# A change to a kernel

A Trainium2 kernel in raw Bass. Each change is traced through the code before it is run; then its result is given, and at the end why.

## The inputs

From the reference program:

~~~python
D_MODEL = 1024
BATCH = 1
SEQ = 1024
DEPTH = 1
N_META = 16
GRID_W = 64
BRANCH_W = D_MODEL // 2
D_MIX = 3 * BRANCH_W
NORM_EPS = 1e-6
NA_HD = 64
NA_HEADS = BRANCH_W // NA_HD
WIN_R = 8
WIN_C = 16
GLA_HEADS = 4
GLA_DV = BRANCH_W // GLA_HEADS
GLA_DK = GLA_DV // 2
GLA_KW = GLA_HEADS * GLA_DK
GLA_LR = 16
GLA_NORMALIZER = 16.0
GLA_CHUNK = 64
GLA_NORM_EPS = 1e-5
RW_N = 64
RW_HEADS = BRANCH_W // RW_N
RW_W_LORA = 64
RW_A_LORA = 64
RW_V_LORA = 32
RW_GN_EPS = 64e-5
CONV_W = 3
NA_COLS = 4 * BRANCH_W
GLA_COLS = 2 * GLA_KW + 2 * BRANCH_W + 2 * GLA_LR
RW_SHIFT_COLS = 3 * BRANCH_W + 2 * RW_W_LORA + 2 * RW_A_LORA
RW_COLS = RW_SHIFT_COLS + BRANCH_W
P_IN = NA_COLS + GLA_COLS + RW_COLS
_first_inputs = first_inputs
_narrow_inputs = first_inputs
DEPTH_2 = 2
N_MIXERS = 2
HEAD_DIM = 64
N_Q_HEADS = D_MODEL // HEAD_DIM
N_KV_HEADS = N_Q_HEADS // 4
GQA_GROUP = N_Q_HEADS // N_KV_HEADS
WINDOW = 128
BLOCK = 128
ROT_DIM = HEAD_DIM // 4
ROPE_THETA = 500000.0
def setup_inputs(seed=0):
    out = dict(first_inputs(seed))
    for name, value in second_inputs(seed + 1).items():
        if name != "x":
            out[name + "_2"] = value
    return out
def setup_inputs(seed=0):
    import zlib
    import numpy as np
    out = dict(_drawn_inputs(seed))
    spreads = {}
    factors = {'attn_sink_2': 64.0, 'lru_b_rgate_2': 55.421, 'lru_b_igate_2': 33.595}
    for name, (base, spread) in spreads.items():
        noise = np.random.default_rng([zlib.crc32(name.encode()), seed]).standard_normal(out[name].shape)
        drawn = base * np.exp(spread * noise) if base else spread * noise
        out[name] = __import__('jax').numpy.asarray(drawn.astype(out[name].dtype))
    for name, factor in factors.items():
        out[name] = (out[name] * factor).astype(out[name].dtype)
    return out
~~~

## The kernel

This version passes the check below. Parts that the changes do not touch are left out, as marked.

~~~python
from contextlib import ExitStack, contextmanager
import numpy as np
import concourse.bass as bass
from concourse import mybir
F32 = mybir.dt.float32
I32 = mybir.dt.int32
U32 = mybir.dt.uint32
ALU = mybir.AluOpType
ACT = mybir.ActivationFunctionType
AX = mybir.AxisListType
P = 128
D = 1024
KD = D // P
SEQ = 1024
META = 16
CH = 64
X0 = CH
M0 = X0 - META
COLS = X0 + SEQ
NT = SEQ // P
NC = SEQ // CH
# ... lines 22 to 43 left out
        self.sem, self.n = sem, 0
    def up(self, by=1):
        self.n += by
        return self.sem, by
    def now(self):
        return self.sem, self.n
# ... lines 50 to 80 left out
def beside(ap, step, at=1):
# ... lines 82 to 91 left out
    gp, done = k.nc.gpsimd, k.constants_done
# ... lines 93 to 100 left out
        gp.affine_select(out=ap, in_=ap, compare_op=ALU.is_ge, fill=0.0, base=base, pattern=[[col, cols]],
                         channel_multiplier=part).then_inc(*done.up())
# ... lines 103 to 122 left out
        at = slice(QUARTER * q, QUARTER * q + NE)
# ... lines 124 to 219 left out
def attention_branch(k, c, ps, io, hnT, mix, sb):
    nc = k.nc
    with stage(k, sb) as st:
# ... lines 223 to 254 left out
        projected, copied, sig, gated = st.sem("projected"), st.sem("copied"), st.sem("gate_sigmoid"), st.sem("gated")
# ... lines 256 to 268 left out
        at = {}
# ... lines 270 to 273 left out
        def taken(s):
            by_vector = kind_of[s] == G
            return (gated if by_vector else copied).sem, sum((x == G) == by_vector for x in kind_of[:s + 1])
# ... lines 277 to 417 left out
        def fill_tensor(pe, t, part):
# ... lines 419 to 426 left out
            elif lo < 48:
# ... lines 428 to 491 left out
        def span_scalar(ac, kind, p, j):
# ... lines 493 to 501 left out
            elif kind == K:
# ... lines 503 to 527 left out
            x.then_inc(*copied.up())
# ... lines 529 to 643 left out
def keep_masks(st, gp, done):
    keep = st.sb("keep", [P, 2, COLS])
    gp.memset(keep[:, :, :], 1.0).then_inc(*done.up())
    gp.wait_ge(*done.now())
    for d, at in ((0, 0), (1, CH - 1)):
        gp.memset(keep[:, d, :].rearrange("p (c t) -> p c t", t=CH)[:, :, at:at + 1], 0.0).then_inc(*done.up())
    return keep
def chunk_sums(ve, out, x, keep, d):
    if d == 0:
        return [ve.tensor_tensor_scan(out[:, :], keep[:, 0, :], x[:, :], 0.0, ALU.mult, ALU.add)]
    back = slice(COLS - 1, X0 - 1, -1)
# ... lines 655 to 661 left out
def by_chunk(ap):
    return ap.rearrange("p (c t) -> p c t", t=CH)
def gla_branch(k, c, ps, io, hnT, mix, sb):
    nc = k.nc
    with stage(k, sb) as st:
        PAIRS, GROUPS = 2, NC // RB
# ... lines 668 to 670 left out
        gd, up = st.sb("gla_gd", [48, COLS]), st.sb("gla_up", [48, 2 * P])
# ... lines 672 to 674 left out
        lw, cum, tmp, qe, ke = ([st.sb(f"gla_{n}{d}", [P, COLS]) for d in range(2)]
# ... lines 676 to 678 left out
        S = [st.sb(f"gla_state{d}", [P, NC + 2, P]) for d in range(2)]
# ... lines 680 to 685 left out
        grown, ended = st.sem("grown"), st.sem("ended")
# ... lines 687 to 927 left out
        def log_scalar(ac, p, d):
            ac.wait_ge(lowered.sem, 2 * p + d + 1)
            s = slice(M0, COLS)
# ... lines 931 to 933 left out
        def grow_scalar(ac, p, d):
            ac.wait_ge(summed.sem, 3 * p + 1 + 2 * d)
            ends, out = by_chunk(cum[d][:, :]), dec[p][d]
# ... lines 937 to 941 left out
            ac.activation(lw[d][:, :], cum[d][:, :], ACT.Exp, scale=-1.0 / 16).then_inc(*grown.up())
            ac.wait_ge(*ended.now())
            ac.activation(cum[d][:, :], cum[d][:, :], ACT.Exp, scale=1.0 / 16).then_inc(*grown.up())
# ... lines 945 to 1020 left out
        def lower_vector(ve, p, d):
            s = slice(M0, COLS)
# ... lines 1023 to 1025 left out
        def sums_vector(ve, p, d):
            s = slice(M0, COLS)
# ... lines 1028 to 1033 left out
        def key_vector(ve, p, j):
            col, n = SPANS[j]
            ready(ve, "k", p, j, 0)
            for d in range(2):
                ve.wait_ge(grown.sem, 4 * p + 2 * d + 1)
                ve.tensor_tensor(ke[d][:, col:col + n], bank("k", p, j, 0)[:, 0:n], lw[d][:, col:col + n],
                                 ALU.mult).then_inc(*done("k", p, j, 0))
        def query_vector(ve, p, j):
            col, n = SEQ_SPANS[j]
            ready(ve, "q", p, j, 0)
            for d in range(2):
                ve.wait_ge(grown.sem, 4 * p + 2 * d + 2)
# ... lines 1046 to 1060 left out
        def chain_vector(ve, p):
            ve.wait_ge(*decayed.now())
            for i in range(NC - 1):
                for d, old, new in ((0, 1 + i, 2 + i), (1, NC - i, NC - 1 - i)):
                    if i:
                        ve.wait_ge(chain.sem, 30 * p + 2 * i + d - 1)
                    ve.scalar_tensor_tensor(S[d][:, new, :], S[d][:, old, :], dec[p][d][:, old:old + 1], S[d][:, new, :],
# ... lines 1068 to 1080 left out
        def norm_vector(ve, p):
            for j in range(2):
                for h in range(2):
                    s = slice(512 * j, 512 * j + 512)
                    ve.wait_ge(rooted.sem, 4 * p + 2 * j + h + 1)
                    ve.wait_ge(*emptied_by("gate", p, j, h))
                    ve.tensor_tensor(tmp[h][:, s], tmp[h][:, s], gate[:, h, s], ALU.mult).then_inc(*scaled.up())
                    ve.wait_ge(*scaled.now())
                    ve.wait_ge(*o_copied.now())
                    ve.scalar_tensor_tensor(o[:, h, s], o[:, h, s], ng[:, 0:1], tmp[h][:, s], ALU.mult,
                                            ALU.mult).then_inc(*normed.up())
        def vector(ve):
# ... lines 1093 to 1129 left out
            norm_vector(ve, 0)
# ... lines 1131 to 1140 left out
            norm_vector(ve, 1)
# ... lines 1142 to 1149 left out
def rwkv_branch(k, c, ps, io, hnT, mix, sb):
    nc = k.nc
    with stage(k, sb) as st:
        PAIRS, GROUPS, FULL = 4, 5, 4
        wb, ahead = k.first + [st.sb("w_block2", [P, KD, P])], [t.now() for t in k.first_in]
        full = lambda name, n=COLS: st.sb("rw_" + name, [P, n])
        r, v, twd, ad = full("r"), full("v"), full("decay_in"), full("alpha_in")
        KB = [st.sb(f"rw_kb{d}", [P, NC + 1, P]) for d in range(2)]
        SLOTS = NC + 1 + FULL
        ar = st.sb("rw_ar", [P, 2, SLOTS, P])
        AR, ar_eye = ([ar[:, 1 - d, s, :] for d in range(2)] for s in (slice(0, NC + 1), slice(NC + 1, SLOTS)))
        gate, bonus, y = full("gate", SEQ), full("bonus", SEQ), full("y", SEQ)
        LANE, ZEROS = 7680, FULL * CH
        work = [st.sb(f"rw_lane{u}", [P, LANE + ZEROS]) for u in range(2)]
# ... lines 1164 to 1168 left out
        S, eps = st.sb("rw_state", [P, 2, CH]), st.sb("rw_eps", [P, 1])
# ... lines 1170 to 1173 left out
        s0 = slice(M0, COLS)
        g, small_in, small_done = st.sem("rw_setup"), st.sem("rw_small_in"), st.sem("rw_small_done")
        w_in = [st.sem(f"rw_w_in{i}") for i in range(3)]
        projected, copied, mixed_in, ranked, lora, tanhed = (st.sem(n) for n in (
            "projected", "raw_copied", "convolved", "low_rank", "lora", "tanhed"))
        padded, summed, excluded, grown, first_grown, ended, alpha_k, alpha_meta = (st.sem(n) for n in (
            "padded", "summed", "excluded", "grown", "first_grown", "ended", "alpha_k", "alpha_meta"))
        squared, totalled, capped, rooted, keyed, scaled_r, built = (st.sem(n) for n in (
            "squared", "totalled", "capped", "rooted", "keyed", "scaled_r", "kb_ar_built"))
        mixed_k, bonus_in, bonused, bonus_out, sig, gated = (st.sem(n) for n in (
            "mixed_k", "bonus_in", "bonus_summed", "bonus_out", "sigmoid", "gated"))
        scored, masked, p0_first, p0_made, inv_masked, eyed = (st.sem(n) for n in (
            "scored", "masked", "inv_first", "inv_made", "inv_masked", "eyed"))
        a_turned, a_copied, kb_turned, kb_copied, v_turned, v_copied = (st.sem(n) for n in (
            "a_turned", "a_copied", "kb_turned", "kb_copied", "v_turned", "v_copied"))
        m_made, m_copied, m5_second, mt_made, mt_copied, mt_second = (st.sem(n) for n in (
            "m_made", "m_copied", "m5_second", "mt_made", "mt_copied", "mt_second"))
        pair_made, pair_ready, tt_made, tt_added = (st.sem(n) for n in ("pair_made", "pair_ready", "tt_made", "tt_added"))
        akv_made, akv_copied, uw_made, uw_copied, uw_second = (st.sem(n) for n in (
            "akv_made", "akv_copied", "uw_made", "uw_copied", "uw_second"))
        qp_made, ds_made, qp_ready, ds_ready = (st.sem(n) for n in ("qp_made", "ds_made", "qp_ready", "ds_ready"))
        stepped, state, y_added = st.sem("stepped"), st.sem("state"), st.sem("y_added")
        n_sum, n_cent, n_sq, n_var, n_root, n_chain, n_done = (st.sem(n) for n in (
            "gn_sum", "gn_centred", "gn_squared", "gn_var", "gn_root", "gn_chain", "gn_done"))
        mix_out = st.sem("mix_out")
        out_in, out_made, out_copied = st.sem("out_in"), st.sem("out_made"), st.sem("out_copied")
        class Lane:
            def __init__(self, G):
                t, n = work[G % 2], 1 if G % GROUPS == 0 else FULL
                self.G, self.n, self.p, self.q = G, n, G // GROUPS, G % GROUPS
                self.first = [0, 0] if self.q == 0 else [1 + FULL * (self.q - 1), 1 + NC - FULL * self.q]
                self.F = FULL * self.p + self.q - 1
                self.bank = ps[3 * (G % 2):3 * (G % 2) + 3]
                self.SC = t[:, 0:4 * n * P].rearrange("p (d h c t) -> p d h c t", d=2, h=2, t=P)
                self.KBT = t[:, 2048:2048 + 4 * n * CH].rearrange("p (h d c t) -> p h d c t", d=2, h=2, t=CH)
                self.VU = t[:, 3072:3072 + 4 * n * CH].rearrange("p (d h c t) -> p d h c t", d=2, h=2, t=CH)
                part = lambda i: t[:, 4096 + 512 * i:4096 + 512 * i + 2 * n * CH]
                tall = lambda i: part(i).rearrange("p (h c t) -> p h c t", h=2, t=CH)
                flat = lambda i: part(i).rearrange("p (d c t) -> p d c t", d=2, t=CH)
                self.M, self.MT = (tall(0), tall(1)), (None, tall(4), tall(5), tall(4), tall(5))
                self.TT, self.AKV, self.aT, self.W = tall(2), tall(3), tall(6), tall(0)
                self.Q, self.P1, self.ds = flat(4), flat(5), flat(3)
                self.part = part
            def tall(self, i):
                return self.bank[i][:, 0:2 * self.n * CH].rearrange("p (h c t) -> p h c t", h=2, t=CH)
            def flat(self, i):
                return self.bank[i][:, 0:2 * self.n * CH].rearrange("p (d c t) -> p d c t", d=2, t=CH)
            def wide(self, i):
                return self.bank[i][:, 0:self.n * P].rearrange("p (c x t) -> p c x t", x=2, t=CH)
            def r_and_kbt(self, rows, d, h, i):
                return beside(self.SC[rows, d, h, i, sr], 2048 + ((2 * h + d) * self.n + i) * CH - (((2 * d + h) * self.n + i) * P + CH))
            def tt_to_mt(self, e):
                return 512 * (0, 2, 3, 2, 3)[e]
            def tt_and_mt(self, rows, e, h, i):
                return beside(self.TT[rows, h, i, :], self.tt_to_mt(e))
            def akv_and_a(self, rows, h, i):
                return beside(self.AKV[rows, h, i, :], 3 * 512)
            def u_and_w(self, rows, d, h):
                return beside(self.VU[rows, d, h], 1024 - 2 * d * self.n * CH, 2)
            def units(self):
                return [(h, i) for i in range(self.n) for h in range(2)]
            def cols(self, d):
                return slice(self.first[d], self.first[d] + self.n)
        K_ = lambda d: HALF[d]
        B_ = lambda d: HALF[1 - d]
        slot_k = lambda d: slice(CH * d, CH * d + CH)
        slot_b = lambda d: slice(CH - CH * d, 2 * CH - CH * d)
        sa, sr = slice(0, CH), slice(CH, 2 * CH)
        def temps(p):
            z, x = work[p % 2], work[1 - p % 2]
            return ([z[:, COLS * i:COLS * i + COLS] for i in range(4)], z[:, 4 * COLS:5 * COLS + 2], x[:, 0:COLS + 2],
# ... lines 1245 to 1251 stand in the diff
        def copies_done(p, block):
            return 6 + 9 * p + 3 * block + 3
        def states(G, i):
            return 33 * (G // GROUPS) + (1 if G % GROUPS == 0 else 8 * (G % GROUPS - 1) + 2 * i + 3)
        def setup_gpsimd(gp):
            def select(ap, n, base, col, part):
                gp.wait_ge(*g.now())
                gp.affine_select(out=ap, in_=ap, compare_op=ALU.is_ge, fill=0.0, base=base, pattern=[[col, n]],
                                 channel_multiplier=part).then_inc(*g.up())
            for t in work:
                gp.memset(t[:, LANE:LANE + ZEROS], 0.0).then_inc(*g.up())
            for t in (*m_sc, *m_inv, eye):
                gp.memset(t[:, :], 1.0).then_inc(*g.up())
            for i, h in enumerate(HALF):
                for d, sign in ((0, 1), (1, -1)):
                    select(m_sc[d][h, sa], CH, -1, sign, -sign)
                    select(m_sc[d][h, sr], CH, 0, sign, -sign)
                select(m_inv[0][h, :], CH, -1, -1, 1)
                select(m_inv[1][h, :], CH, -1, -1 if i else 1, 1 if i else -1)
                select(eye[h, :], CH, 0, 1, -1)
                select(eye[h, :], CH, 0, -1, 1)
            gp.wait_ge(*g.now())
            gp.memset(eps[:, :], 64e-5).then_inc(*g.up())
            gp.memset(ar[:, :, NC + 1:SLOTS, :], 0.0).then_inc(*g.up())
            gp.wait_ge(*g.now())
            for d in range(2):
                gp.tensor_tensor(ar_eye[d][:, :, sr], ar_eye[d][:, :, sr],
                                 eye[:, :].unsqueeze(1).broadcast_to([P, FULL, CH]), ALU.add).then_inc(*g.up())
            for t in (r, v):
                gp.memset(t[:, 0:M0], 0.0).then_inc(*g.up())
            for t in KB:
                gp.memset(t[:, 0, :], 0.0).then_inc(*g.up())
        def prepare_gpsimd(gp, p):
            if p:
                gp.wait_ge(*eyed.now())
            (excl0, _, excl1, _), raw_z, raw_x, (kx, kk, _), tmp = temps(p)
            edges = [raw_z[:, M0:M0 + 1], raw_z[:, COLS + 1:COLS + 2], excl0[:, 0:M0], excl1[:, 0:M0],
                     raw_x[:, M0:M0 + 1], raw_x[:, COLS + 1:COLS + 2], kx[:, 0:M0], kk[:, 0:M0]]
            if p:
                gp.wait_ge(ds_made.sem, GROUPS * p - 1)
            for t in edges[0:4 if p else 8]:
                gp.memset(t, 0.0).then_inc(*padded.up())
            for d, excl in enumerate((excl0, excl1)):
                gp.wait_ge(summed.sem, 3 * p + 1 + 2 * d)
                gp.tensor_tensor(excl, temps(p)[0][2 * d + 1], excl, ALU.subtract).then_inc(*excluded.up())
            if p:
                gp.wait_ge(ds_made.sem, GROUPS * p)
                for t in edges[4:]:
# ... lines 1300 to 1309 stand in the diff
            for d in range(2):
                gp.tensor_tensor(L.TT[B_(d)], L.SC[B_(d), d, :, :, sa],
                                 eye[B_(d), :].unsqueeze(1).unsqueeze(1).broadcast_to([CH, 2, L.n, CH]),
                                 ALU.add).then_inc(*eyed.up())
        def gpsimd(gp):
            for p in range(PAIRS):
                prepare_gpsimd(gp, p)
                for q in range(GROUPS):
                    group_gpsimd(gp, GROUPS * p + q)
        PROJECTED = 6 + 11 * PAIRS
        out_left = lambda b: hnT[:, b // 2, 512 * (b % 2):512 * (b % 2) + 512]
        out_rows = lambda b: hnT[:, 3 + b // 2, 512 * (b % 2):512 * (b % 2) + 512]
        out_kept = lambda q: k.first[q // 2][:, :, :].rearrange("p k c -> p (k c)")[:, 512 * (q % 2):512 * (q % 2) + 512]
        def load_out(sp):
            sp.wait_ge(projected.sem, PROJECTED)
            for b in range(6):
                sp.dma_start(out_left(b), io["w_out"][0][b * P:(b + 1) * P, 0:512]).then_inc(*out_in.up(16))
                sp.dma_start(out_rows(b).rearrange("p (q t) -> p q t", q=4),
                             mix[b].rearrange("p (q r t) -> p q r t", q=4, r=2)[:, :, 0, :]).then_inc(*out_in.up(16))
        def load_small(sp):
            for name, t in (("rw_conv", conv), ("rw_w0", w0), ("rw_a0", a0)):
                sp.dma_start(t[:, :, :].rearrange("p a b -> p (a b)"), io[name + "_cols"]).then_inc(*small_in.up(16))
            for n in ("k_k", "k_a", "r_k", "ln_g", "ln_b"):
                sp.dma_start(vec[n][:, :], io[f"rw_{n}_cols"]).then_inc(*small_in.up(16))
            sp.dma_start(wup[:, :], io["rw_w_up"][0].rearrange("d r c -> (d r) c")).then_inc(*small_in.up(16))
            sp.dma_start(aup[:, :], io["rw_a_up"][0].rearrange("d r c -> (d r) c")).then_inc(*small_in.up(16))
        def sync(sp):
            cols = [RW0 + 3 * BW, RW0 + 3 * BW + P]
            ends = [3, 6]
            for p in range(PAIRS):
                cols += [RW0 + j * BW + p * P for j in (1, 0, 2)] + [RW0 + 3 * BW + 2 * P + p * P]
                ends += [spans_done(p, j) for j in range(4)]
            for i, col in enumerate(cols):
                if i >= 3:
                    sp.wait_ge(projected.sem, ends[i - 3])
                if i >= 2:
                    sp.dma_start(wb[i % 3][:, :, :], w3[:, :, col:col + P]).then_inc(*w_in[i % 3].up(16))
                if i == 2:
                    load_small(sp)
                if i >= 10 and i % 4 == 2:
                    store(sp, i // 4 - 2)
            store(sp, PAIRS - 2)
            load_out(sp)
            store(sp, PAIRS - 1)
            sp.wait_ge(mix_out.sem, 32 * PAIRS)
        def store(sp, p):
            for i in range(2):
                s = slice(512 * i, 512 * i + 512)
                sp.wait_ge(n_done.sem, 2 * p + i + 1)
                sp.dma_start(mix[p + 8][:, s], y[:, s]).then_inc(*mix_out.up(16))
        def block_tensor(pe, i, banks, spans, parts=None):
            if i < 2:
                pe.wait_ge(*ahead[i])
            else:
                pe.wait_ge(w_in[i % 3].sem, 16 * (i // 3 + (i % 3 == 2)))
            for j, (col, n) in spans:
                lo, hi = parts or (0, KD)
                for d in range(lo, hi):
                    m = pe.matmul(banks[j][:, 0:n], wb[i % 3][:, d, :], hnT[:, d, col:col + n], start=d == 0,
                                  stop=d == KD - 1)
                if hi == KD:
                    m.then_inc(*projected.up())
        def lora_tensor(pe, p, items):
            bank = Lane(GROUPS * p).bank
            for i in items:
                which, j, d = i // 6, i % 6 // 2, i % 2
                col, n = SPANS[j]
                if i < 3:
                    if p == 0:
                        pe.wait_ge(copied.sem, 9)
                        pe.wait_ge(tanhed.sem, 1)
                        pe.wait_ge(mixed_in.sem, 6)
                    else:
                        pe.wait_ge(ds_ready.sem, 2 * (GROUPS * p - 1))
                        pe.wait_ge(qp_ready.sem, 2 * (GROUPS * p - 1))
                else:
                    pe.wait_ge(lora.sem, 12 * p + i - 2)
                pe.matmul(bank[i % 3][:, 0:n], (wup, aup)[which][HALF[d], p * P:p * P + P],
                          (twd, ad)[which][HALF[d], col:col + n]).then_inc(*ranked.up())
        def k_tensor(pe, p, j):
            if p:
                pe.wait_ge(lora.sem, 12 * p + 10 + j)
            else:
                pe.wait_ge(copied.sem, 1 + j)
            block_tensor(pe, 2 + 4 * p, Lane(GROUPS * p).bank, [(j, SPANS[j])])
        def r_tensor(pe, p, j, lo=0, hi=KD):
            if lo == 0:
                if p == 0:
                    pe.wait_ge(copied.sem, 4 + j)
                elif j == 0:
                    pe.wait_ge(qp_ready.sem, 2 * GROUPS * p - 1)
                elif j == 1:
                    pe.wait_ge(ds_ready.sem, 2 * GROUPS * p)
                else:
                    pe.wait_ge(qp_ready.sem, 2 * GROUPS * p)
            block_tensor(pe, 3 + 4 * p, Lane(GROUPS * p + 1).bank, [(j, SPANS[j])], (lo, hi))
        def totals_tensor(pe, p):
            pe.wait_ge(squared.sem, p + 1)
            for j, (col, n) in enumerate(SPANS):
                pe.wait_ge(copied.sem, copies_done(p, 0) + j + 1)
                pe.matmul(Lane(GROUPS * p + 1).bank[j][:, 0:n], c["halves"][:, :],
                          temps(p)[3][1][:, col:col + n]).then_inc(*totalled.up())
        def v_tensor(pe, p, j):
            if p == 0:
                pe.wait_ge(lora.sem, 12)
            pe.wait_ge(copied.sem, copies_done(p, 0))
            block_tensor(pe, 4 + 4 * p, Lane(GROUPS * p).bank, [(j, SPANS[j])])
        def gate_tensor(pe, p, lo, hi):
            bank = Lane(GROUPS * p + 1).bank
            pe.wait_ge(capped.sem, 3 * p + 3)
            for i in range(lo, hi):
                block_tensor(pe, 5 + 4 * p, bank, [(i // KD, SEQ_SPANS[i // KD])], (i % KD, i % KD + 1))
        def bonus_tensor(pe, p):
            pe.wait_ge(bonus_in.sem, 2 * p + 2)
            if p:
                pe.wait_ge(n_root.sem, 4 * p)
            for i in range(2):
                pe.matmul(ps[6 + i][:, :], c["halves"][:, :],
                          temps(p)[4][:, 512 * i:512 * i + 512]).then_inc(*bonused.up())
        def norm_sum_tensor(pe, p):
            pe.wait_ge(y_added.sem, 16 * p + 16)
            pe.wait_ge(state.sem, states(GROUPS * p + 4, 3))
            for i in range(2):
                pe.matmul(ps[6 + i][:, :], c["halves"][:, :], y[:, 512 * i:512 * i + 512]).then_inc(*n_sum.up())
        def norm_var_tensor(pe, p):
            for i in range(2):
                pe.wait_ge(n_sq.sem, 2 * p + i + 1)
                pe.matmul(ps[6 + i][:, :], c["halves"][:, :], norm_tmp(p, i)).then_inc(*n_var.up())
        def scores_tensor(pe, G, d):
            L = Lane(G)
            if d == 0:
# ... lines 1441 to 1447 stand in the diff
                else:
                    pe.wait_ge(qp_ready.sem, 2 * (G - 1) - 1)
                    pe.wait_ge(ds_ready.sem, 2 * (G - 1))
            else:
                pe.wait_ge(masked.sem, 4 * G + 2)
            for i in range(L.n):
                for h in range(2):
                    x = pe.matmul(L.bank[h][:, i * P:i * P + P], KB[d][HALF[h], L.first[d] + i, :],
                                  AR[d][HALF[h], L.first[d] + i, :])
            x.then_inc(*scored.up())
        def powers_tensor(pe, G, second):
            L = Lane(G)
            if second:
                pe.wait_ge(p0_first.sem, G + 1)
            elif L.q >= 2:
                pe.wait_ge(qp_ready.sem, 2 * (G - 1))
            for i in range(L.n):
                for h, d in (((1, 0), (0, 1)) if second else ((0, 0), (1, 1))):
                    x = pe.matmul(L.tall(2)[B_(d), h, i, :], AR[d][HALF[h], L.first[d] + i, sa],
                                  KB[d][HALF[h], L.first[d] + i, slot_b(d)])
            x.then_inc(*(p0_made if second else p0_first).up())
        def a_tensor(pe, G):
            L = Lane(G)
            pe.wait_ge(inv_masked.sem, G + 1)
            for i in range(L.n):
                for d in range(2):
                    x = pe.matmul(L.tall(2)[B_(d), :, i, :], AR[d][:, L.first[d] + i, sa], c["ident"][:, :])
            x.then_inc(*a_turned.up())
        def kb_tensor(pe, G):
            L = Lane(G)
            pe.wait_ge(masked.sem, 4 * G + 4)
            for d in range(2):
                for i in range(L.n):
                    for h in range(2):
                        x = pe.transpose(L.flat(h)[:, d, i, :], KB[d][HALF[h], L.first[d] + i, :], c["ident"][HALF[h], HALF[h]])
            x.then_inc(*kb_turned.up())
        def v_turn_tensor(pe, G):
            L = Lane(G)
            pe.wait_ge(a_copied.sem, G + 1)
            for i in range(L.n):
                for d in range(2):
                    at = CH * (L.first[d] + i)
                    x = pe.matmul(L.tall(2)[K_(d), :, i, :], v[:, at:at + CH], c["ident"][:, :])
            x.then_inc(*v_turned.up())
        def m_copies(G, e):
            return 7 * G + (0, 1, 2, 4, 6, 7)[e]
        def m0_t(L, d, h, i):
            return L.SC[B_(d), d, h, i, sa]
        def power(L, e, d, h, i):
            return L.M[e % 2][B_(d), h, i, :]
        def power_t(L, e, d, h, i):
            return m0_t(L, d, h, i) if e == 0 else L.MT[e][B_(d), h, i, :]
        def square_wait(pe, G, e):
            if e == 0:
                pe.wait_ge(inv_masked.sem, G + 1)
                pe.wait_ge(kb_copied.sem, 2 * G + 2)
                return
            pe.wait_ge(m_copied.sem, m_copies(G, e))
            if e == 5:
                pe.wait_ge(m5_second.sem, G + 1)
            elif e == 1:
                pe.wait_ge(mt_copied.sem, G + 1)
                pe.wait_ge(mt_second.sem, G + 1)
        def pair_wait(pe, G, e, h):
            if e == 1:
# ... lines 1513 to 1591 left out
        def last_level_and_akv_tensor(pe, G):
            L, N = Lane(G - 1), Lane(G)
# ... lines 1594 to 1596 left out
            old, new = L.units(), N.units()
            for u in range(len(new)):
                if u < len(old):
                    x = inverse_unit(pe, L, 5, *old[u])
                    if u == len(old) - 1:
# ... lines 1602 to 1615 left out
        def first_level_and_uw_tensor(pe, G):
            L, N = Lane(G - 1), Lane(G)
# ... lines 1618 to 1627 left out
        def qpd_tensor(pe, G):
# ... lines 1629 to 1646 left out
            for d in range(2):
                for i in range(L.n):
                    for h in range(2):
                        x = pe.matmul(y_bank[HALF[h], d, i, :], L.VU[:, d, h, i, :], L.SC[:, d, h, i, sr])
# ... lines 1651 to 1667 left out
        def out_tensor(pe, first, last):
            for u in range(first, last):
# ... lines 1670 to 1674 left out
                elif u == 18:
# ... lines 1676 to 1705 left out
        def between_tensor(pe, p):
            G, old, new = GROUPS * p - 1, p > 0, p < PAIRS
            if old:
# ... lines 1709 to 1719 left out
            if old:
# ... lines 1721 to 1724 left out
            if old:
# ... lines 1726 to 1728 left out
            if old:
                qpd_tensor(pe, G)
            elif new:
                lora_tensor(pe, p, range(12))
            for i in range(4):
# ... lines 1734 to 1736 left out
                if old:
# ... lines 1738 to 1741 left out
            if old:
# ... lines 1743 to 1745 left out
            if old:
# ... lines 1747 to 1810 left out
        def lora_scalar(ac, p):
            bank, (sig0, _, sig1, _) = Lane(GROUPS * p).bank, temps(p)[0]
            for i in range(12):
# ... lines 1814 to 1819 left out
                elif j == 0:
                    ac.activation(KB[d][:, 0, slot_b(d)][:, M0:], bank[i % 3][:, 0:META], ACT.Sigmoid,
                                  bias=bias).then_inc(*alpha_meta.up())
                    ac.activation(KB[d][:, 1:1 + (n - META) // CH, slot_b(d)], by_chunk(bank[i % 3][:, META:n]), ACT.Sigmoid,
                                  bias=bias).then_inc(*lora.up())
                else:
                    ac.activation(KB[d][:, col // CH:(col + n) // CH, slot_b(d)], by_chunk(bank[i % 3][:, 0:n]), ACT.Sigmoid,
                                  bias=bias).then_inc(*lora.up())
        def grow_scalar(ac, p, d):
            excl, csum = temps(p)[0][2 * d:2 * d + 2]
            ac.wait_ge(summed.sem, 3 * p + 1 + 2 * d)
            ac.activation(KB[d][:, :, slot_k(d)], by_chunk(csum), ACT.Exp, scale=DECAY).then_inc(*grown.up())
            ends, out = by_chunk(csum), dec[p % 2][d]
# ... lines 1833 to 1837 left out
        def alpha_scalar(ac, p, d):
            excl, col = temps(p)[0][2 * d], slice(p, p + 1)
            ac.wait_ge(excluded.sem, 2 * p + d + 1)
            ac.activation(AR[d][:, :, sa], by_chunk(excl), ACT.Exp, scale=-DECAY).then_inc(*first_grown.up())
# ... lines 1842 to 1844 left out
            ac.activation(by_chunk(excl), KB[d][:, :, slot_b(d)], ACT.Identity, bias=vec["one_k_a"][:, col],
# ... lines 1846 to 1889 left out
        def between_scalar(ac, p):
            G, old, new = GROUPS * p - 1, p > 0, p < PAIRS
# ... lines 1892 to 1894 left out
            if old:
# ... lines 1896 to 1898 left out
            if old and new:
                lora_scalar(ac, p)
            if old:
                m_scalar(ac, G, 5)
            if old and new:
                ac.preload_act_table_set("natural_log_exp_and_others")
                grow_scalar(ac, p, 0)
            if old:
                uw_scalar(ac, G)
            if new:
                copy_raw(ac, raw_z, zb, spans_done(p, 0) - 3, copied)
            if new and not old:
# ... lines 1911 to 1913 left out
            if new:
# ... lines 1915 to 1917 left out
                ac.wait_ge(mixed_in.sem, 6 + 9 * p + 3)
                ac.activation(kk[:, s0], kx[:, s0], ACT.Square, scale=vec["k_k"][:, p:p + 1]).then_inc(*squared.up())
                if old:
                    ac.wait_ge(qp_ready.sem, 2 * G + 2)
                for d in range(2):
                    ac.activation(AR[d][:, :, sr], by_chunk(temps(p)[0][2 * d + 1]), ACT.Exp, scale=-DECAY).then_inc(*grown.up())
                ac.wait_ge(padded.sem, 8 * p + 8)
                copy_raw(ac, raw_x, xb, spans_done(p, 1) - 3, copied)
# ... lines 1926 to 1929 left out
            if old:
# ... lines 1931 to 1938 left out
            if new:
                copy_raw(ac, raw_z, zb, spans_done(p, 2) - 3, copied)
# ... lines 1941 to 1945 left out
        def scalar(ac):
            ac.wait_ge(padded.sem, 8)
            for j in range(2):
                copy_raw(ac, temps(0)[1 + j], ps[3 * j:3 * j + 3], 3 * j, copied)
            ac.wait_ge(mixed_in.sem, 3)
# ... lines 1951 to 1976 left out
        def convolve(ve, out, blk, raw, copies):
            tap = lambda i: conv[:, i, blk:blk + 1]
            ve.wait_ge(copied.sem, copies)
            ve.tensor_scalar(out[:, s0], raw[:, 1 + M0:1 + COLS], tap(1), None, ALU.mult).then_inc(*mixed_in.up())
            ve.wait_ge(*mixed_in.now())
            ve.scalar_tensor_tensor(out[:, s0], raw[:, M0:COLS], tap(0), out[:, s0], ALU.mult, ALU.add).then_inc(*mixed_in.up())
            ve.wait_ge(*mixed_in.now())
            ve.scalar_tensor_tensor(out[:, s0], raw[:, 2 + M0:2 + COLS], tap(2), out[:, s0], ALU.mult,
                                    ALU.add).then_inc(*mixed_in.up())
# ... lines 1986 to 2027 left out
        def qpd_vector(ve, G):
            L = Lane(G)
            ve.wait_ge(qp_made.sem, G + 1)
            for d in range(2):
                ve.tensor_tensor(beside(L.Q[:, d], 512, 2), L.wide(2 * d),
                                 beside(AR[d][:, L.cols(d), sr], (NC + 1 - L.first[d]) * P, 2),
# ... lines 2034 to 2075 left out
        def growth_vector(ve, p, d):
            ve.wait_ge(grown.sem, 4 * p + (1 + d))
# ... lines 2078 to 2080 left out
        def key_vector(ve, p, d):
            excl, kx = temps(p)[0][2 * d], temps(p)[3][0]
            ve.wait_ge(alpha_k.sem, 2 * p + d + 1)
            ve.wait_ge(mixed_in.sem, 6 + 9 * p + 3)
            ve.wait_ge(padded.sem, 8 * p + 8)
            ve.tensor_tensor(excl, kx, excl, ALU.mult).then_inc(*mixed_k.up())
        def norm_vector(ve, p):
            col = lambda n: vec[n][:, p:p + 1]
            for i in range(2):
                s, tmp = slice(512 * i, 512 * i + 512), norm_tmp(p, i)
                ve.wait_ge(n_root.sem, 4 * p + 2 * i + 2)
                ve.scalar_tensor_tensor(y[:, s], y[:, s], col("ln_g"), tmp, ALU.mult, ALU.mult).then_inc(*n_chain.up())
                ve.wait_ge(*n_chain.now())
                ve.scalar_tensor_tensor(y[:, s], y[:, s], col("ln_b"), bonus[:, s], ALU.add, ALU.add).then_inc(*n_chain.up())
                ve.wait_ge(*n_chain.now())
                ve.tensor_tensor(y[:, s], y[:, s], gate[:, s], ALU.mult).then_inc(*n_done.up())
        def between_vector(ve, p):
            G, old, new = GROUPS * p - 1, p > 0, p < PAIRS
            if new:
                (excl0, _, excl1, _), raw_z, raw_x, (kx, kk, nrm), tmp = temps(p)
            if old:
                pair_vector(ve, G, 3)
                chain_vector(ve, G - 1, 0)
                chain_vector(ve, G - 1, 1)
                m5_vector(ve, G)
                tt_vector(ve, G, 4)
                chain_vector(ve, G - 1, 2)
                if new:
                    sums_vector(ve, p, 0)
                chain_vector(ve, G - 1, 3)
                y_vector(ve, G - 1, True)
                tt_vector(ve, G, 5)
                if new:
                    sums_vector(ve, p, 1)
                uw_vector(ve, G)
            elif new:
                ve.wait_ge(padded.sem, 8)
            if old:
                qpd_vector(ve, G)
            if new:
                convolve(ve, kx, p + 4, raw_z, copies_done(p, 0))
                if not old:
                    for d in range(2):
                        sums_vector(ve, p, d)
            for i in range(4):
                if old:
                    chain_vector(ve, G, i)
                if new:
                    (growth_vector if i < 2 else key_vector)(ve, p, i % 2)
            if old:
                y_vector(ve, G, True)
            if new:
                for d, excl in enumerate((excl0, excl1)):
                    ve.wait_ge(mixed_k.sem, 2 * p + d + 1)
                    ve.wait_ge(keyed.sem, 3 * p + d + 1)
                    ve.tensor_tensor(KB[d][:, :, slot_k(d)], KB[d][:, :, slot_k(d)], by_chunk(excl),
                                     ALU.mult).then_inc(*built.up())
                for j, (col, n) in enumerate(SPANS):
                    ve.wait_ge(totalled.sem, 3 * p + j + 1)
                    ve.tensor_scalar(nrm[:, col:col + n], Lane(GROUPS * p + 1).bank[j][:, 0:n], 1e-24, None,
                                     ALU.max).then_inc(*capped.up())
            if old:
                for i in range(2):
                    s = slice(512 * i, 512 * i + 512)
                    ve.wait_ge(n_sum.sem, 2 * (p - 1) + i + 1)
                    ve.wait_ge(y_added.sem, 16 * p)
                    ve.scalar_tensor_tensor(y[:, s], ps[6 + i][:, :], -1.0 / CH, y[:, s], ALU.mult,
# ... lines 2148 to 2153 stand in the diff
                ve.wait_ge(*keyed.now())
                for d in range(2):
                    ve.tensor_tensor(KB[d][:, :, slot_b(d)], KB[d][:, :, slot_b(d)], by_chunk(kk), ALU.mult).then_inc(*built.up())
                    ve.wait_ge(first_grown.sem, 2 * p + d + 1)
                    ve.scalar_tensor_tensor(AR[d][:, :, sa], by_chunk(kk), -1.0, AR[d][:, :, sa], ALU.mult,
                                            ALU.mult).then_inc(*built.up())
# ... lines 2160 to 2169 stand in the diff
                ve.wait_ge(n_done.sem, 2 * p)
            for i in range(2):
                s = slice(512 * i, 512 * i + 512)
                ve.wait_ge(bonused.sem, 2 * p + i + 1)
                ve.tensor_tensor(bonus[:, s], ps[6 + i][:, :], v[:, X0 + 512 * i:X0 + 512 * i + 512], ALU.mult).then_inc(*bonus_out.up())
        def gate_vector(ve, p, i):
            s = slice(512 * i, 512 * i + 512)
            ve.wait_ge(sig.sem, 2 * p + i + 1)
            ve.tensor_tensor(gate[:, s], Lane(GROUPS * p + 1).bank[i][:, :], gate[:, s], ALU.mult).then_inc(*gated.up())
        def vector(ve):
            ve.wait_ge(small_in.sem, 16 * 10)
            ve.tensor_scalar(vec["one_k_a"][:, :], vec["k_a"][:, :], -1.0, 1.0, ALU.mult, ALU.add).then_inc(*small_done.up())
            ve.tensor_scalar(vec["r_k"][:, :], vec["r_k"][:, :], 0.5, None, ALU.mult).then_inc(*small_done.up())
            ve.wait_ge(small_done.sem, 2)
            convolve(ve, twd, 12, temps(0)[1], 3)
            convolve(ve, ad, 13, temps(0)[2], 6)
            ve.wait_ge(g.sem, g.n)
            for p in range(PAIRS):
                between_vector(ve, p)
                G = GROUPS * p
# ... lines 2190 to 2195 stand in the diff
                    mt_vector(ve, G)
                    if q:
                        tt_vector(ve, G - 1, 5)
                    pair_vector(ve, G, 1)
                    if q:
                        uw_vector(ve, G - 1)
                    else:
                        gate_vector(ve, p, 0)
                    pair_vector(ve, G, 2)
                    if q:
                        qpd_vector(ve, G - 1)
                    if q == 0:
                        gate_vector(ve, p, 1)
                    if q == 1:
                        chain_vector(ve, G - 1, 0)
                    if q == GROUPS - 1:
                        break
                    pair_vector(ve, G, 3)
                    masks_vector(ve, G + 1, 0)
                    if q >= 2:
                        chain_vector(ve, G - 1, 0)
                    masks_vector(ve, G + 1, 1)
                    powers_vector(ve, G + 1)
                    if q >= 2:
                        chain_vector(ve, G - 1, 1)
                    m5_vector(ve, G)
                    tt_vector(ve, G, 4)
                    if q >= 2:
                        chain_vector(ve, G - 1, 2)
                        chain_vector(ve, G - 1, 3)
                        y_vector(ve, G - 1, True)
            between_vector(ve, PAIRS)
        setup_gpsimd(nc.gpsimd)
        gpsimd(nc.gpsimd)
        sync(nc.sync)
        tensor(nc.tensor)
        scalar(nc.scalar)
        vector(nc.vector)
def load_out_project(sp, src, blocks, w, wt, xt, src_in, w_in, taken, beside=lambda t: None):
    wv = w.rearrange("(b p) n -> p b n", p=P)
    def rows(t):
        sp.dma_start(xt[t % 4][:, :, :],
                     src[0:blocks, :, t * P:(t + 1) * P].rearrange("b p t -> p b t")).then_inc(*src_in[t % 4].up(16))
        beside(t)
    rows(0)
    for b in range(0, blocks, 2):
        sp.dma_start(wt[:, b:b + 2, :], wv[:, b:b + 2, :]).then_inc(*w_in[b // 2].up(16))
    for t in range(1, 4):
        rows(t)
    for t in range(4, NT):
        sp.wait_ge(taken.sem, 2 * (t - 3))
        rows(t)
def out_products(pe, ps, blocks, wt, xt, src_in, w_in, used, taken):
    for t in range(NT):
        u = t % 4
        pe.wait_ge(src_in[u].sem, 16 * (t // 4 + 1))
        if t >= 4:
            pe.wait_ge(taken.sem, 2 * (t - 3))
        for b in range(blocks):
            if t == 0 and b % 2 == 0:
                pe.wait_ge(w_in[b // 2].sem, 16)
            for h in range(2):
                m = pe.matmul(ps[2 * u + h][:, :], xt[u][:, b, :], wt[:, b, 512 * h:512 * h + 512], start=b == 0,
                              stop=b == blocks - 1)
        m.then_inc(*used.up())
def block_one_out(k, ps, io, mix, X, sb):
    nc = k.nc
    with stage(k, sb) as st:
        BLOCKS, HALF_K, PAIRS = 12, 6, 4
# ... lines 2265 to 2533 left out
def windowed_attention(k, c, ps, io, X, mix, sb):
    nc = k.nc
    with stage(k, sb) as st:
        HQ, HD, PAIRS = 16, 64, 8
# ... lines 2538 to 2569 left out
        made, joined, copied, w_summed, x_summed = (st.sem(n) for n in (
# ... lines 2571 to 2664 left out
        def turn_tensor(pe, s):
# ... lines 2666 to 2670 left out
            elif s >= 2:
                pe.wait_ge(sined.sem, s - 1)
            pe.matmul(turn_bank(s)[:, :], rot[:, :], raw[:, side(s)]).then_inc(*turned.up())
        def block_product(pe, p, name, weights, x):
            back, join = FREED[name]
            if join is None:
                pe.wait_ge(copied.sem, p + 1)
            elif p + back >= 0:
# ... lines 2679 to 2730 left out
        def qkv_scalar(ac):
            for p in range(SEVENS):
# ... lines 2733 to 2735 left out
                ac.activation(kept[:, :], bank(p, "11")[:, :], ACT.Copy).then_inc(*copied.up())
# ... lines 2737 to 2778 left out
        def join(ve, out, a, b, op=ALU.add):
            ve.tensor_tensor(out, a, b, op).then_inc(*joined.up())
        def join_raw(ve, s, a, b, op=ALU.add):
# ... lines 2782 to 2785 left out
        def qkv_vector(ve):
            sum_inputs(ve)
            ve.wait_ge(small_in.sem, 64)
            for p in range(SEVENS):
# ... lines 2790 to 2792 left out
                ve.wait_ge(copied.sem, p + 1)
# ... lines 2794 to 3004 left out
def lru(k, c, ps, io, X, mix, sb):
    nc = k.nc
    with stage(k, sb) as st:
        BLK, N, PAIRS = 256, 4, 4
# ... lines 3009 to 3031 left out
        small_in, zeroed, series, grown = st.sem("l_small_in"), st.sem("l_zeroed"), st.sem("l_series"), st.sem("l_series_exp")
        w_in, wg_in, wo_in, ln_in = [st.sem(f"l_w_in{i}") for i in range(4)], st.sem("l_wg_in"), st.sem("l_wo_in"), st.sem("ln_in")
        x_again = [st.sem(f"l_x_again{t}") for t in range(NT)]
        made, copied, joined, w_summed, x_summed = (st.sem(n) for n in (
# ... lines 3036 to 3059 left out
        def freed(use):
# ... lines 3061 to 3064 left out
            return (copied.sem, q + 1) if name == "11" else (joined.sem, joined_at(q, FREED[name]))
# ... lines 3066 to 3097 left out
        def setup_scalar(ac):
            ac.wait_ge(series.sem, 1)
            ac.activation(sm[0][:, :, :], sm[0][:, :, :], ACT.Exp).then_inc(*grown.up())
            ac.wait_ge(zeroed.sem, 2)
        def setup_vector(ve):
# ... lines 3103 to 3106 left out
            ve.wait_ge(grown.sem, 1)
# ... lines 3108 to 3236 left out
        def scalar(ac):
            def keep(q):
# ... lines 3239 to 3241 left out
                ac.activation(kept[:, :], bank(use_of(q, "11"))[:, :], ACT.Copy).then_inc(*copied.up())
# ... lines 3243 to 3317 left out
        def vector(ve):
# ... lines 3319 to 3333 left out
            def join_first(q):
                ve.wait_ge(made.sem, made_at(q, "12b21"))
                ve.wait_ge(copied.sem, q + 1)
# ... lines 3337 to 3579 left out
def moe(k, c, ps, io, layer, X, rows, out, sb):
    nc = k.nc
    with stage(k, sb) as st:
# ... lines 3583 to 3590 left out
        at, atf = st.sb("m_top_at", [NE, CAP], U32), st.sb("m_top_at_float", [NE, CAP])
        gates, tokens = st.sb("m_gates", [P, NE]), st.sb("m_tokens", [P, NE], I32)
        stat, aff = [st.sb(f"m_st{i}", [P, 6]) for i in range(NT)], st.sb("m_aff_tiles", [P, NT, NE + 1])
        SLOTS, FAST = 4 + NT, 2
# ... lines 3595 to 3617 left out
        grown, y_out, eps = st.sem("grown"), [st.sem(f"y_rows_out{i}") for i in range(4)], st.sb("ln_eps", [P, 1])
# ... lines 3619 to 3734 left out
        def tensor(pe):
            pe.matmul(ps[7][:, 0:P], c["ones"][:, :], c["before"][:, :]).then_inc(*placed.up())
            for k in range(NT + 2):
# ... lines 3738 to 3761 left out
                if k >= 2:
# ... lines 3763 to 3766 left out
                    elif k >= 4:
# ... lines 3768 to 3910 left out
        def scalar(ac):
# ... lines 3912 to 3935 left out
            def scaled_rows():
                for t in range(NT):
# ... lines 3938 to 3940 left out
                    ac.activation(x, X[:, t, :], ACT.Copy, scale=ALPHA).then_inc(*grown.up())
                    ac.wait_ge(*grown.now())
# ... lines 3943 to 4071 left out
        def vector(ve):
            ve.tensor_reduce(aff[:, 0, NE:], c["after"][:, :], AX.X, ALU.add).then_inc(*numbered.up())
# ... lines 4074 to 4123 left out
            def sum_first(e, j):
                if e == SEVEN[0] and j == 0:
                    ve.wait_ge(grown.sem, NT)
# ... lines 4127 to 4381 left out
def program(nc, io, out, mix, rows):
    with ExitStack() as ctx:
# ... lines 4384 to 4386 left out
        with phase(nc, k) as own:
            hnT = own("hnT", [P, KD, COLS], F32)
# ... lines 4389 to 4442 left out
~~~

## The check

Each version is built for the chip and then run in the instruction-level simulator with its race detector on. The run must end, and the outputs must be finite and agree with the reference within bounds. A version can fail by a data race, a semaphore race, a deadlock, NaN or inf, wrong values, a read of memory that it has not written, or a refusal by the build. The simulator fills memory that was never written with NaN and refuses most reads of bytes that still belong to an earlier tile. The race detector takes semaphore waits and drains, with what follows from them, as order. Queue order serves between TensorE's matmuls and transposes, except in the row-tile case below; on another engine it does not order a compute instruction's write after an earlier compute instruction's read, whatever the distance. It also counts as data races, when nothing orders them, two engines on one PSUM bank and 32-partition quadrant, reads included; two matmuls from different row tiles of one tiling mode into one bank and quadrant; and two Pool instructions in which different Q7 cores both read or both write the same 16 partitions, the cores being counted from each operand's start partition. A wait on an engine's compute instruction covers its earlier compute instructions. Most reads of SBUF or PSUM bytes last written under another tensor's name are refused, padding included.

## Change 1, to the kernel above

~~~diff
--- before.py
+++ after.py
@@ -1245,7 +1245,8 @@
                     [x[:, COLS + 2 + COLS * i:2 * COLS + 2 + COLS * i] for i in range(3)],
                     x[:, 4 * COLS + 2:4 * COLS + 2 + SEQ])
         def norm_tmp(p, i):
-            return work[(p + 1) % 2][:, COLS + 512 * i:COLS + 512 * i + 512]
+            at = (COLS, 3072 + 4 * CH)[i]
+            return work[(p + 1) % 2][:, at:at + 512]
         keep = keep_masks(st, nc.gpsimd, g)
         def spans_done(p, block):
             return 6 + 11 * p + (3, 6, 9, 11)[block]
@@ -1300,10 +1301,6 @@
                     gp.memset(t, 0.0).then_inc(*padded.up())
             gp.wait_ge(mixed_k.sem, 2 * p + 2)
             gp.tensor_tensor(tmp, excl0[:, X0:], excl1[:, X0:], ALU.add).then_inc(*bonus_in.up())
-            gp.wait_ge(mixed_in.sem, 6 + 9 * p + 6)
-            for d in range(2):
-                gp.wait_ge(grown.sem, 4 * p + 3 + d)
-                gp.tensor_tensor(AR[d][:, :, sr], AR[d][:, :, sr], by_chunk(r[:, :]), ALU.mult).then_inc(*scaled_r.up())
         def group_gpsimd(gp, G):
             L = Lane(G)
             gp.wait_ge(masked.sem, 4 * G + 4)
@@ -1441,7 +1438,7 @@
                 if L.q == 0:
                     pe.wait_ge(built.sem, 6 * (L.p + 1))
                     pe.wait_ge(scaled_r.sem, 2 * (L.p + 1))
-                    pe.wait_ge(mixed_in.sem, 6 + 9 * (L.p + 1))
+                    pe.wait_ge(copied.sem, copies_done(L.p, 2))
                 elif L.q == 1:
                     pe.wait_ge(gated.sem, 2 * (L.p + 1))
                     pe.wait_ge(capped.sem, 3 * (L.p + 1))
@@ -2148,6 +2145,10 @@
                                             ALU.add).then_inc(*n_cent.up())
             if new:
                 convolve(ve, r, p, raw_x, copies_done(p, 1))
+                ve.wait_ge(*mixed_in.now())
+                for d in range(2):
+                    ve.wait_ge(grown.sem, 4 * p + 3 + d)
+                    ve.tensor_tensor(AR[d][:, :, sr], AR[d][:, :, sr], by_chunk(r[:, :]), ALU.mult).then_inc(*scaled_r.up())
                 ve.wait_ge(rooted.sem, 2 * p + 2)
                 ve.scalar_tensor_tensor(kk[:, s0], kx[:, s0], vec["k_k"][:, p:p + 1], nrm[:, s0], ALU.mult,
                                         ALU.mult).then_inc(*keyed.up())
@@ -2160,10 +2161,10 @@
                 ve.wait_ge(bonus_in.sem, 2 * p + 1)
                 ve.wait_ge(*mixed_in.now())
                 ve.scalar_tensor_tensor(tmp, tmp, vec["r_k"][:, p:p + 1], r[:, X0:], ALU.mult, ALU.mult).then_inc(*bonus_in.up())
-            if old:
-                norm_vector(ve, p - 1)
             if new:
                 convolve(ve, v, p + 8, raw_z, copies_done(p, 2))
+            elif old:
+                norm_vector(ve, p - 1)
         def bonus_vector(ve, p):
             ve.wait_ge(*mixed_in.now())
             if p:
@@ -2190,6 +2191,8 @@
                 masks_vector(ve, G, 0)
                 masks_vector(ve, G, 1)
                 powers_vector(ve, G)
+                if p:
+                    norm_vector(ve, p - 1)
                 bonus_vector(ve, p)
                 for q in range(GROUPS):
                     G = GROUPS * p + q
~~~

### Trace

1. Hunks in order.
   - `norm_tmp`: half 0 stays at `COLS`=1088..1600 of `work[(p+1)%2]`; half 1 moves from 1600..2112 to 3328..3840.
   - `prepare_gpsimd`: loses waits on `mixed_in` 6+9p+6 and `grown` 4p+3+d, and the two `scaled_r` multiplies on `AR[d][:, :, sr]`.
   - `scores_tensor`, q=0: wait on `mixed_in` 6+9(p+1) becomes `copied` `copies_done(L.p, 2)`.
   - `between_vector`: gains the two multiplies after the r convolve.
   - `norm_vector(p-1)` leaves `between_vector` unless p=PAIRS; the v convolve stays.
   - `vector`: `norm_vector(p-1)` goes after `powers_vector(ve, G)`, before `bonus_vector`, for p=1..3.

2. Layout of the longer-lived `norm_tmp`. `norm_tmp(p-1, i)` lies in `work[p%2]`, and Lane(5p) lies in `work[5p%2]`=`work[p%2]`, with n=1. That lane holds SC 0..512, KBT 2048..2304, VU 3072..3328, and parts at 4096+512i of 128 columns each. Half 0 (1088..1600) and half 1 (3328..3840) are both clear; the old half 1 would have crossed KBT at 2048..2112. `u_and_w` steps by 1024-2dn·64 and lands at 4096+64h, so it also misses half 1.

3. Half 1 now lies over csum1 of `temps(p)`, columns 3264..4352, where it used to lie over csum0. Can the normalisation write it while csum1 is still read? The late reader is the ScalarE `AR[d][:, :, sr]` Exp, d=1, before `copy_raw(ac, raw_x, ...)`. `totals_tensor` waits `copied` at `copies_done(p, 0) + j + 1`, which for p=1 is 19, 20, 21: exactly the raw_x copies, later on ScalarE than both Exps. VectorE waits `totalled` 3p+j+1 before its y centring (`n_cent`). The writer's lines are left out, but the square it feeds to `norm_var_tensor` is of centred y, so it follows `n_cent`; that chain covers csum1 as well as csum0. The Pool subtraction reading csum1 is covered through `excluded` and `alpha_scalar`, earlier on ScalarE.

4. At p=PAIRS the halves lie in `work[0]`, the buffer of Lane(18) with n=4. Its VU is 3072..4096, so half 1 overlaps. VU(18) is read by TensorE in `qpd_tensor`. `norm_sum_tensor` is later in that queue, waits `y_added` 16p+16, and `n_sum` gates the centring. TensorE reads are thereby complete before any write.

5. When is `norm_tmp` reused? Lane(5p+2), n=4, writes SC 0..2048 in `masks_vector(G+1)` at q=1. The last reads of `norm_tmp` are in `norm_vector`'s first op, followed by `ve.wait_ge(*n_chain.now())`, so VectorE's own later write has its order. Writes to VU of 5p+2 come by way of products whose PE scores wait on VectorE's later instructions.

6. The moved multiply. Operands are `AR[d][:, :, sr]` [128,17,64] and `by_chunk(r)` [128,17,64], since 1088=17·64. All are SBUF, full partitions, legal on VectorE. r columns 0..48 are Pool memsets, covered by `ve.wait_ge(g.sem, g.n)`. The rest is the convolve, closed by `ve.wait_ge(*mixed_in.now())`, which is 6+9p+6 there: 12 for p=0, 21 for p=1, 39 for p=3. The Exp that wrote AR is awaited at `grown` 4p+3 and 4p+4. Those Exps precede the raw_x copies that the convolve already awaited, so there is no new blocking.

7. `scaled_r` still rises twice a pair, now from one VectorE stream; the scores wait 2(p+1) matches. `qpd_vector` reads the product after `qp_made`, which follows scores that awaited `scaled_r`. The next pair's r convolve overwrites r that VectorE's multiply read; PE waited `scaled_r`, and VectorE later waits on PE results, so that is ordered.

8. Removed Pool waits: what did they cover? Pool's next instructions are in `group_gpsimd`, after `masked` 4G+4, later on VectorE than the convolves. The next `prepare_gpsimd` waits `eyed` and `ds_made`. Nothing is exposed.

9. The weaker scores wait. `copies_done(p,2)` is 15+9p: 15, 24, 33, 42, three copies per block after six at the start. The v projection used Lane(5p).bank, the banks that scores(5p) overwrites, and its reader is the v copy, now awaited directly.
   - Does PE still see a finished v in `v_turn_tensor`? Scores d=1 wait `masked` 4G+2, a VectorE instruction after the v convolve.
   - Does a Lane(5p) write hit raw_z (4352..5442) during that convolve? `masks_vector` writes SC at 0..512, over excl0, whose readers are covered by `built` and `bonus_in` 2p+1. TT at 5120 is Pool's, after `masked`. The body of `powers_vector` is left out; M[0] is at 4096..4224, below raw_z. VectorE then passes `bonus_vector`'s wait on `mixed_in.now()`.

10. Can the later `norm_vector` deadlock? It needs scores(5p) and powers(5p). The printed PE waits are `built`, `scaled_r`, `copied`, `masked`, and `p0_first`, none fed by `n_done`. `n_root` comes from the normalisation before the new v copies. The `sync` queue blocks in `store(0)` at i=10 on `n_done`, but the pair-1 gate weights went out at i=9; likewise i=13 precedes `store(1)` at 14. For p=3, `store(2)` follows i=17, the last weights; `load_out` starts later, and where PE first uses it is left out. `bonus_vector`'s wait `n_done` 2p comes after `norm_vector(p-1)` on VectorE, so it is met.

11. Overwrites of what `norm_vector` reads. `bonus` is rewritten after the `n_done` wait. y is rewritten from `y_vector(G-1, ...)` at q≥2; its store wait is left out and unchanged. `gate` is rewritten by ScalarE's sigmoid, whose lines are left out. A wait there on `n_done` would hold: gate's projection is the last block (11 after 9), so the sigmoid follows the v copies and nothing printed in scores or powers needs it. An order borrowed from the old position before the v convolve would not hold. No printed line decides this.

12. Forecast: no printed line yields a fault. The riskiest new access is half 1 of `norm_tmp` at 3328..3840; it is closed by `totals_tensor`'s `copied` wait against csum1, and by VU's end at 3328 for n=1. The residual risk is the unseen sigmoid write to `gate`, which would be a data race. The version is expected to pass.

Verdict before the run: it passes the check (chance of passing: 80 in 100).

### Result

The version passed the check. It also gave the right result on a Trainium2 chip.

## Why change 1 passed

A near version failed with a data race:

~~~text
RaceCondition: Single-core race (core 0)
READ(rw_lane1_5) without proper synchronization with prior op WRITE(rw_lane1_5) which is Activation instruction #660, but this READ is only synchronized with Activation instructions through #658.
Prior Instruction I-13578 : ACT Activation wait:S[kb_turned_5]>=6 out=[dt.float32@rw_lane1_5_set+2048:[[7936, 128], [1, 128]]] in=[dt.float32@bank3_set:[[512, 128], [1, 128]], 0, 1, 0] func=ActivationFunctionType.Copy  update:S[kb_copied_5]++1
[cut]
~~~

From that version to this one:

~~~diff
--- before.py
+++ after.py
@@ -1246,5 +1246,6 @@
                     x[:, 4 * COLS + 2:4 * COLS + 2 + SEQ])
         def norm_tmp(p, i):
-            return work[(p + 1) % 2][:, COLS + 512 * i:COLS + 512 * i + 512]
+            at = (COLS, 3072 + 4 * CH)[i]
+            return work[(p + 1) % 2][:, at:at + 512]
         keep = keep_masks(st, nc.gpsimd, g)
         def spans_done(p, block):
~~~

The easiest break is the later `norm_vector(p - 1)`. It now follows `masks_vector(ve, G, 1)`, whose `masked` count reaches 4G+4, so `kb_tensor` may turn KB and ScalarE may copy it into `KBT` before the norm factor is read.

For G=5 (p=1) the lane is `work[1]`, n=1: `KBT` is columns 2048..2304 and VU 3072..3328. The old half 1 of `norm_tmp` was 1600..2112, sharing 2048..2112 with `KBT`. `at = (COLS, 3072 + 4 * CH)[i]` puts it at 3328..3840, after VU and below the parts from 4096.

The near version differed only in `norm_tmp`. Its message names I-13578, #660, writing 128 columns at `rw_lane1_5_set+2048` after `kb_turned_5` reached 6: the `KBT` copy of G=5. The read is cut; likely it is `norm_vector`'s first multiply with `tmp`, half 1, ordered only through #658.

Before the change, `norm_vector` stood ahead of `masks_vector(ve, G, 0)`, so the `masked` wait in `kb_tensor` kept the copy behind it.

The deciding rule comes from the message: ScalarE's write and the read need a semaphore order. The Trainium skill's overview likewise calls unsynced concurrent access to the same memory a real hazard. The passing version was also right on a chip; no chip run of the near version is shown.

The trace in hindsight. The forecast was right. Step 2 decided it: the old half 1 "would have crossed KBT at 2048..2112", columns that lie inside the write at 2048..2176 in the near version's message, and the new half is clear of SC, `KBT`, VU and the parts.



Step 3 relied on left-out lines for the writer of `norm_tmp`, step 9 for the body of `powers_vector`, step 10 for the first TensorE use after `load_out`, and step 11 for the sigmoid's wait before it rewrites `gate`. The pass settles the `gate` doubt and the deadlock doubt for the simulator. The right result on a chip is a separate observation and does not show which unseen wait orders `gate`.

To carry over. When a read of scratch is moved later, past the point where a reused buffer's next owner may start writing, lay the scratch columns against every region of that owner at its actual size, here n=1, including regions that another engine fills.
